# A change to a kernel

A Trainium2 kernel in Tile. Each change is traced through the code before it is run; then its result is given, and at the end why.

## The inputs

From the reference program:

~~~python
D_MODEL = 1024
BATCH = 1
SEQ = 512
DEPTH = 2
CHUNK = 64
HEAD_DIM = 64
N_HEADS_A = 8
N_IDX_HEADS = 8
D_IDX = 64
TOPK_MAX = 256
Q_BLOCK = 128
N_HEADS_B = 8
N_PAST_CHUNKS = 8
BAND = (N_PAST_CHUNKS + 1) * CHUNK
REL_LO = -(CHUNK - 1)
REL_HI = 256
N_REL = REL_HI - REL_LO + 1
ROT_DIM = HEAD_DIM // 4
ROPE_THETA = 500000.0
D_FF = -(-8 * D_MODEL // (3 * 256)) * 256
EPS = 1e-6
W_A = N_HEADS_A * HEAD_DIM
W_B = N_HEADS_B * HEAD_DIM
INDEX_SCALE = (D_IDX ** -0.5) * (N_IDX_HEADS ** -0.5)
IN_SIZES = (W_A, HEAD_DIM, HEAD_DIM, N_IDX_HEADS * D_IDX, D_IDX, N_IDX_HEADS,
            W_B, W_B, W_B, D_MODEL, D_MODEL)
D_IN = sum(IN_SIZES)
kernel_name = 'chunk_causal_hybrid_dsa_band_attention_block'
_drawn_inputs = setup_inputs
def setup_inputs(seed: int = 0) -> dict:
    key = jax.random.key(seed)
    ks = jax.random.split(key, 20)
    f32 = jnp.float32
    D = D_MODEL
    nrm = lambda k, shape, scale: jax.random.normal(k, shape, f32) * scale
    x = nrm(ks[0], (BATCH, SEQ, D), 1.0)
    c = nrm(ks[1], (BATCH, D), 1.0)
    offset = jax.random.randint(ks[2], (BATCH, 1), 0, 4096, dtype=jnp.int32)
    positions = (offset + jnp.arange(SEQ, dtype=jnp.int32)[None, :]).astype(jnp.int32)
    return {
        'x': x,
        'c': c,
        'positions': positions,
        'w_ada': nrm(ks[3], (DEPTH, D, 6 * D), 0.5 * D ** -0.5),
        'b_ada': nrm(ks[4], (DEPTH, 6 * D), 0.02),
        'g_mix': 1.0 + nrm(ks[5], (DEPTH, D), 0.02),
        'w_in': nrm(ks[6], (DEPTH, D, D_IN), D ** -0.5),
        'b_in': nrm(ks[7], (DEPTH, D_IN), 0.02),
        'qn_a': 1.0 + nrm(ks[8], (DEPTH, HEAD_DIM), 0.02),
        'kn_a': 1.0 + nrm(ks[9], (DEPTH, HEAD_DIM), 0.02),
        'qn_b': 1.0 + nrm(ks[10], (DEPTH, HEAD_DIM), 0.02),
        'kn_b': 1.0 + nrm(ks[11], (DEPTH, HEAD_DIM), 0.02),
        'rel_bias': nrm(ks[12], (DEPTH, N_HEADS_B, N_REL), 0.1),
        'w_oa': nrm(ks[13], (DEPTH, W_A, D), W_A ** -0.5),
        'w_ob': nrm(ks[14], (DEPTH, W_B, D), W_B ** -0.5),
        'w_out': nrm(ks[15], (DEPTH, D, D), D ** -0.5),
        'g_ffn': 1.0 + nrm(ks[16], (DEPTH, D), 0.02),
        'w_gu': nrm(ks[17], (DEPTH, D, 2 * D_FF), D ** -0.5),
        'w_down': nrm(ks[18], (DEPTH, D_FF, D), D_FF ** -0.5),
    }
def setup_inputs(seed=0):
    import zlib
    import numpy as np
    out = dict(_drawn_inputs(seed))
    spreads = {}
    factors = {'g_mix': 8.0,
     'b_in': 6.628,
     'qn_a': 8.0,
     'kn_a': 8.0,
     'qn_b': 8.0,
     'kn_b': 8.0,
     'rel_bias': 8.0,
     'g_ffn': 6.64}
    for name, (base, spread) in spreads.items():
        noise = np.random.default_rng([zlib.crc32(name.encode()), seed]).standard_normal(out[name].shape)
        drawn = base * np.exp(spread * noise) if base else spread * noise
        out[name] = jnp.asarray(drawn.astype(out[name].dtype))
    for name, factor in factors.items():
        out[name] = (out[name] * factor).astype(out[name].dtype)
    return out
~~~

## The kernel

This version passes the check below. Parts that the changes do not touch are left out, as marked.

~~~python
import bisect
import heapq
from contextlib import ExitStack
import numpy as np
import concourse.bass as bass
import concourse.tile as tile
from concourse import mybir
from concourse._compat import with_exitstack
F32 = mybir.dt.float32
F32R = mybir.dt.float32r
I32 = mybir.dt.int32
AF = mybir.ActivationFunctionType
OP = mybir.AluOpType
AX = mybir.AxisListType
D = 1024
L = 512
DEPTH = 2
KC = D // 128
TB = L // 128
FF = 2816
FC = FF // 128
# ... lines 22 to 37 left out
TUNE = {
# ... lines 39 to 48 left out
    for _ in gen:
        pass
def weave(main, side, ratio, lead=0.0):
    done, spent, due = False, 0.0, lead
    for cost in main:
        spent += cost
        while not done and spent >= due:
            step = next(side, None)
            if step is None:
                done = True
# ... lines 59 to 104 left out
    def bitcast(self, dt):
        return View(self.tile, self.v, self.how + (("bitcast", (dt,), {}),))
    def to_broadcast(self, shape):
        return View(self.tile, np.broadcast_to(self.v, shape), self.how + (("to_broadcast", (shape,), {}),))
    def rearrange(self, pattern, **sizes):
        return View(self.tile, rearranged(self.v, pattern, sizes), self.how + (("rearrange", (pattern,), sizes),))
    def real(self):
        o = self.tile.get()
        for name, args, kw in self.how:
# ... lines 114 to 131 left out
class StandIn(View):
# ... lines 133 to 139 left out
        self.pool, self.args, self.kw = pool, (list(shape), dt), dict(name=name)
        if tag is not None:
            pass
        self.tag, self.bufs, self.psum, self.made = tag, bufs, psum, None
        self.seen = []
        self.users = []
    def get(self):
        if self.made is None:
            self.made = self.pool.tile(*self.args, **self.kw)
        return self.made
class Node:
    __slots__ = ("i", "eng", "calls", "busy", "lat", "pred", "after", "succ", "port", "kind", "nbytes", "rank", "start", "left",
                 "ready", "done")
class Program:
    def __init__(self, nc):
        self.nodes, self.slots, self.open, self.last = [], {}, None, None
        self.kept, self.idle = {}, False
        self.eng = {"PE": nc.tensor, "DVE": nc.vector, "ACT": nc.scalar, "POOL": nc.gpsimd, "SP": nc.sync}
# ... lines 158 to 161 left out
    def atom(self):
        return Atom(self)
    def in_order(self, *engines):
        self.kept = {e: None for e in engines}
    def node(self, eng):
        n = Node()
        n.i, n.eng, n.calls, n.busy, n.lat = len(self.nodes), eng, [], 0.0, 0.0
        n.pred, n.after, n.succ, n.port, n.kind, n.nbytes = set(), set(), [], False, "", 0
        if self.idle:
            n.kind = "idle"
        self.nodes.append(n)
# ... lines 173 to 177 left out
    def add(self, eng, method, args, kw):
# ... lines 179 to 184 left out
        n.calls.append((method, args, kw))
        writes = [args[0]] if isinstance(args[0], View) else []
        reads = [a for a in args[1:] if isinstance(a, View)]
        for k, a in kw.items():
            if isinstance(a, View):
                (writes if k == "accum_out" else reads).append(a)
        busy, lat, port = cost(eng, method, writes, reads, args, kw)
        n.lat = n.busy + lat
        n.busy += busy
        n.port |= port
        if method == "dma_start":
            w = (writes + reads)[0]
            n.nbytes = 4 * w.v.size
            if w.tile.tag == "wa":
                n.kind = "ada" if self.kept else "sum"
            elif w.tile.tag in ("relw", "kA", "bias"):
                n.kind = "table"
            elif reads:
                n.kind = "copy"
        if eng == "PE" and kw.get("tile_position") is not None:
            n.kind = "tiled"
        for a in reads:
            self.touch(n, a, False)
        for a in writes:
            self.touch(n, a, True)
    def touch(self, n, a, write):
        t = a.tile
        box = a.box()
        if not t.users or t.users[-1] != n.i:
            t.users.append(n.i)
        keep = []
        for (b, m, w) in t.seen:
# ... lines 217 to 223 left out
            keep.append((b, m, w))
        keep.append((box, n.i, write))
        t.seen = keep
    def order(self):
        nodes = self.nodes
        begins = {}
        for tiles in self.slots.values():
            for t in tiles:
                if t.users:
                    begins.setdefault(t.users[0], []).append(t)
# ... lines 234 to 237 left out
        for tiles in self.slots.values():
            used = [t for t in tiles if t.users]
            for k, t in enumerate(used):
                w = AHEAD.get(t.tag, 1)
# ... lines 242 to 244 left out
        for n in nodes:
            if n.eng == "SP":
                if n.kind == "copy":
# ... lines 248 to 250 left out
                if n.kind not in ("ada", "sum"):
                    loads.append(n.i)
# ... lines 253 to 267 left out
        for n in reversed(nodes):
# ... lines 269 to 272 left out
            elif n.eng == "PE":
# ... lines 274 to 276 left out
        port = dma = t = 0.0
        kind = ""
# ... lines 279 to 283 left out
        while len(out) < len(nodes):
# ... lines 285 to 291 left out
            for e in self.eng:
                if free[e] > t or not ripe[e]:
                    continue
                for at, (_, i) in enumerate(ripe[e]):
# ... lines 296 to 299 left out
                    if (n.busy > (0.5 if early else 0.9) or n.kind == "idle") and any(
                            r < t + 0.7 * n.busy and nodes[j].eng == e and nodes[j].rank > n.rank + (0.3 if early else 2.0) for r, j in coming):
                        continue
                    if all(any(f <= t for f, _ in spaces[b.key]) for b in begins.get(i, ())):
# ... lines 304 to 306 left out
                ripe[e].pop(at)
                for b in begins.get(i, ()):
# ... lines 309 to 311 left out
                    b.kw.update(tag=f"{b.tag}{k[1]}", bufs=1)
                n.start = t
                extra = 0.0
                if e == "PE":
                    if t < COLD:
                        extra = n.busy
                    if (n.kind == "tiled") != (kind == "tiled"):
                        extra += 0.21
                    kind = n.kind
                if n.nbytes:
                    dma = max(dma, t + 1.7) + n.nbytes / 340e3
                    n.done = dma + (2.3 if e == "POOL" else LATE.get(n.kind, 0.6))
                else:
                    n.done = t + extra + n.lat
                free[e] = t + extra + n.busy
                heapq.heappush(events, free[e])
                if e == "POOL" and n.port:
                    port = max(port, free[e])
                out.append(i)
                for b in ends.get(i, ()):
                    b.left -= 1
                    b.freed = max(b.freed, n.done)
                    if not b.left:
                        spaces[b.key].append((b.freed + HOP, b.at))
                        heapq.heappush(events, b.freed + HOP)
                for s, data in n.succ:
# ... lines 338 to 340 left out
                    elif m.eng == e:
                        r = free[e] if e == "PE" else n.done
                    else:
                        r = n.done + HOP + (MARGIN if m.eng == "PE" else 0.0)
# ... lines 345 to 348 left out
        return out
    def issue(self):
        def real(a):
            return a.real() if isinstance(a, View) else a
        for i in self.order():
            n = self.nodes[i]
            e = self.eng[n.eng]
            for method, args, kw in n.calls:
                getattr(e, method)(*[real(a) for a in args], **{k: real(a) for k, a in kw.items()})
HOP, MARGIN, COLD, EARLIEST = 0.06, 0.25, 11.0, 20.0
AHEAD = {}
LATE = {"ada": 1.3, "sum": 3.0, "table": 2.0}
EARLY = 5
def cost(eng, method, writes, reads, args, kw):
    n = max(a.free() for a in writes + reads)
    if method == "dma_start":
        return (0.5 if eng == "SP" else 1.2), 2.2, False
    if eng == "PE":
        cols = args[0].free()
        if method == "transpose":
            return 0.108, 0.26, False
        if kw.get("tile_position") is not None:
# ... lines 371 to 376 left out
    if eng == "ACT":
        b = (0.072 if on_psum else 0.095) + 0.845e-3 * n + half
        for k in ("bias", "scale"):
            if isinstance(kw.get(k), View):
                b += 0.09
                break
        if "accum_out" in kw:
            return b + 0.093, b + 0.28, False
        return b, b + 0.095, False
    if eng == "POOL":
# ... lines 387 to 392 left out
    elif method in ("tensor_scalar", "tensor_copy", "memset"):
# ... lines 394 to 400 left out
    if "accum_out" in kw:
        b += 0.07
    return b, b + 0.085, (two or method in ("tensor_scalar", "tensor_copy")) and not on_psum
class Engine:
    def __init__(self, program, name):
        self.program, self.name = program, name
    def __getattr__(self, method):
        def call(*args, **kw):
            if "accum_out" not in kw and method in ("memset",):
                pass
            self.program.add(self.name, method, args, kw)
# ... lines 412 to 422 left out
    def tile(self, shape, dt, name=None, tag=None, bufs=1):
        t = StandIn(self.pool, shape, dt, name, tag, bufs, self.psum)
        if tag is not None:
            same = self.program.slots.setdefault((id(self.pool), tag), [])
            t.key = (id(self.pool), tag)
            same.append(t)
        return t
@with_exitstack
def trunk(ctx, tc, xT_d, c_d, pos_d, wada_d, cols_d, wmisc_d, wy_d, bmisc_d, by_d, wg_d, qk16_d, relb_d, wo_d, wout_d,
          wgu_d, wdn_d, out_d):
    nc = tc.nc
    prog = Program(nc)
    V, S, G, T, Q = (prog.engine(e) for e in ("DVE", "ACT", "POOL", "PE", "SP"))
    const = ctx.enter_context(tc.tile_pool(name="const", bufs=1))
    wts = ctx.enter_context(tc.tile_pool(name="wts", bufs=3))
    work = ctx.enter_context(tc.tile_pool(name="work", bufs=2))
    small = ctx.enter_context(tc.tile_pool(name="small", bufs=4))
    psum = ctx.enter_context(tc.tile_pool(name="psum", bufs=1, space=bass.MemoryType.PSUM))
    const, wts, work, small = (prog.pool(p) for p in (const, wts, work, small))
# ... lines 442 to 445 left out
    UB = {"qA": 8, "kA": 2, "kB": 8, "qB": 4, "vb": 4, "sx": TUNE["sx"], "pt": 8, "wk": 3, "yo": 8}
    PB = {"pj": 4, "s": 2, "t": 1, "y": 1}
    def unit(tag, dt=F32):
        return work.tile([128, 512], dt, name="u_" + tag, tag=tag, bufs=UB[tag])
    def unit4(dt=F32):
        return work.tile([128, TB, 512], dt, name="u_z", tag="z", bufs=1)
    def ps(tag):
        return psum.tile([128, 512], F32, name="p_" + tag, tag=tag, bufs=PB[tag])
# ... lines 454 to 457 left out
        return ps("pj" if spare[0] and every and turn[tag] % every == 0 else tag)
    def sm(tag, w, bufs=4):
        return small.tile([128, w], F32, name="s_" + tag, tag=tag, bufs=bufs)
    HALF = (slice(0, 256), slice(256, 512))
# ... lines 462 to 474 left out
    G.affine_select(idn, idn, pattern=[[1, 128]], compare_op=OP.is_equal, fill=0.0, base=0, channel_multiplier=-1)
    xT = const.tile([128, KC, L], F32, name="xT")
    acc = const.tile([128, L], F32, name="acc")
# ... lines 478 to 494 left out
        p = ps("pj")
# ... lines 496 to 499 left out
        prog.idle = True
        for _ in range(n):
            T.matmul(p[:, 0:128], idn, a[:, 0:128], start=True, stop=True)
        prog.idle = False
# ... lines 504 to 532 left out
        G.tensor_tensor(cs, cs, cs, op=OP.mult)
# ... lines 534 to 550 left out
        V.tensor_scalar(i, r.bitcast(I32), 1, None, op0=OP.logical_shift_right)
        V.tensor_scalar(y.bitcast(I32), i, -1.0, RSQRT_SEED, op0=OP.mult, op1=OP.add)
        for _ in range(3):
# ... lines 554 to 558 left out
    def ada(l, blocks, ws=None):
# ... lines 560 to 574 left out
    pace = [0.0, 0.0]
    def queue_ada(l, blocks):
        pending.extend((l, b) for b in blocks)
    def flush_ada(l, last):
        while any(x == (l, last) for x in pending):
            a, b = pending.pop(0)
            ada(a, [b])
    def tick():
        pace[1] = pace[1] + pace[0] if pending else 0.0
        while pending and pace[1] >= 1.0:
            pace[1] -= 1.0
            a, b = pending.pop(0)
            ada(a, [b])
    def weights(src, n, pool=None):
        tick()
        if apart[0]:
            apart[1] += 1
            own = apart[1] % 4 < 3
            hi = wts.tile([128, 1024], F32R, name="w_hi", tag="wh" if own else "wr", bufs=3)
            lo = wts.tile([128, 1024], F32R, name="w_lo", tag="wl" if own else "wr", bufs=3)
            G.dma_start(hi[:, :n], src)
            S.activation(lo[:, :n], hi[:, :n].bitcast(F32), AF.Copy, scale=-1.0)
            G.dma_start(lo[:, :n], src, accum_op=OP.add)
            return hi, lo
        raw = wts.tile([128, 1024], F32, name="w_raw", tag="wr", bufs=WB["wr"])
        Q.dma_start(raw[:, :n], src)
        hi = wts.tile([128, 1024], F32R, name="w_hi", tag="wh", bufs=WB["wh"])
        S.activation(hi[:, :n], raw[:, :n], AF.Copy)
        lo = wts.tile([128, 1024], F32R, name="w_lo", tag="wl", bufs=WB["wl"])
        if pool is None:
            pool = mode[0]
        e = G if pool and nw[0] % pool == pool - 1 else V
        nw[0] += 1
        e.tensor_tensor(lo[:, :n], raw[:, :n], hi[:, :n].bitcast(F32), op=OP.subtract)
        return hi, lo
    def mm3(p, lhs, rhs, start, stop, **kw):
        (lh, ll), (rh, rl) = lhs, rhs
        with prog.atom():
            T.matmul(p, lh, rh, start=start, stop=False, **kw)
# ... lines 614 to 621 stand in the diff
        return g
    def norm_scale(rb, c):
        nt = (c.stop - c.start) // 128
        pss = ps("t")
        for t in range(nt):
            T.matmul(pss[:, t * 128:(t + 1) * 128], acc[:, c.start + t * 128:c.start + (t + 1) * 128], ones, start=True, stop=True)
        r = sm("rstd", TB, 2)[:, 0:nt]
        V.tensor_scalar(r, pss.rearrange("p (t c) -> p t c", t=TB)[:, 0:nt, 0], 1.0 / D, EPS, op0=OP.mult, op1=OP.add)
        G.tensor_tensor(r, r, nhalf[:, 0:nt], op=OP.pow)
        yield TUNE["nb"]
        pr = ps("t")
        for t in range(nt):
            T.matmul(pr[:, t * 128:(t + 1) * 128], r[:, t:t + 1].to_broadcast([128, 128]), idn, start=True, stop=True)
        S.activation(rb[:, c], pr[:, 0:c.stop - c.start], AF.Copy)
        yield 1.0
    def norm_apply(l, g, shn, rb, hs, ks, c, ts=None, tag="sx"):
        for k in ks:
            hi, lo = hs[k][0][:, c], hs[k][1][:, c]
            t = unit(tag)[:, 0:c.stop - c.start] if ts is None else ts[k][:, c]
            V.scalar_tensor_tensor(t, xT[:, k, c], g[:, k:k + 1], rb[:, c], op0=OP.mult, op1=OP.mult)
            S.activation(hi, t, AF.Identity, bias=modcol(l, shn, k))
            V.scalar_tensor_tensor(lo, t, modcol(l, shn, k), hi.bitcast(F32), op0=OP.add, op1=OP.subtract)
    def tblk(h, t):
        return tuple(a[:, t * 128:(t + 1) * 128] for a in h)
    def y_group(hs, l, g, pp, k0=0, k1=4, ts=range(TB), ws=None):
        spare[0] = False
        for kp in range(k0, k1):
# ... lines 649 to 654 left out
            for j in range(2):
                k = 2 * kp + j
                w = (hi[:, j * 512:(j + 1) * 512], lo[:, j * 512:(j + 1) * 512])
                for t in ts:
                    mm3(pp[t], tblk(hs[k], t), w, k == 0, k == KC - 1)
                    yield 0.65
    def misc_group(hs, l, pm, k0=0, k1=2, ts=range(TB), ws=None):
        for kp in range(k0, k1):
# ... lines 663 to 665 left out
            for j in range(4):
                k = 4 * kp + j
                w = (hi[:, j * 200:(j + 1) * 200], lo[:, j * 200:(j + 1) * 200])
                for t in ts:
                    mm3(pm[t][:, 0:200], tblk(hs[k], t), w, k == 0, k == KC - 1)
                    yield 0.31
    def x_block(w, hs, p, cost=0.65):
        n = len(hs)
        for k in range(n):
            mm3(p, w[k] if isinstance(w, list) else tuple(a[:, k * 128:(k + 1) * 128] for a in w), hs[k], k == 0, k == n - 1)
            yield cost
    def weights_in(src, n, homes):
        raw = wts.tile([128, 1024], F32, name="w_raw", tag="wr", bufs=WB["wr"])
        Q.dma_start(raw[:, :n], src)
        parts = []
        for o, tag in zip(range(0, n, 512), homes):
            c = slice(0, min(512, n - o))
            hi, lo = (work.tile([128, 512], F32R, name=t, tag=t, bufs=2) if t == "relw" else unit(t, F32R) for t in tag)
            S.activation(hi[:, c], raw[:, o:o + c.stop], AF.Copy)
            V.tensor_tensor(lo[:, c], raw[:, o:o + c.stop], hi[:, c].bitcast(F32), op=OP.subtract)
# ... lines 686 to 692 stand in the diff
        sh = [128, TB, n, 16]
        a, b = (unit("sx")[:, 0:TB * n * 16].rearrange("p (t h d) -> p t h d", t=TB, h=n) for _ in range(2))
        z16 = z[:, :, :, 0:16]
        for j in range(2):
            e.tensor_tensor(b[:, :, :, 8 * j:8 * j + 8], z[:, :, :, 8 - 8 * j:16 - 8 * j],
                            sg[:, :, None, 8 * j:8 * j + 8].to_broadcast([128, TB, n, 8]), op=OP.mult)
        e.tensor_tensor(a, z16, cg[:, :, None, :].to_broadcast(sh), op=OP.mult)
        e.tensor_tensor(z16, a, b, op=OP.add)
# ... lines 701 to 703 left out
    def head_scale(z):
        r = sm("hr", TB * H, 1)
        for t in range(TB):
            sq = unit("sx")
            S.activation(sq, z[:, t, :], AF.Square)
# ... lines 709 to 711 left out
    def q_stacks(z, heads, tag, out, cost, off=0):
        for i in range(0, len(heads), 2):
            p = bank("s")
            with prog.atom():
                for t in range(TB):
                    T.transpose(p[:, t * 128:(t + 1) * 128], z[:, t, off + i * 64:off + (i + 2) * 64], idn)
            halves = (slice(0, 64), slice(64, 128))
            for j in range(2):
                out[heads[i + j]] = unit(tag, F32R)
                S.activation(out[heads[i + j]][halves[j]], p[halves[j]], AF.Copy)
            for j in range(2):
                st = out[heads[i + j]]
                V.tensor_tensor(st[halves[1 - j]], p[halves[j]], st[halves[j]].bitcast(F32), op=OP.subtract)
            yield cost
    def k_dup(zs, tag, out, key, cost, colm=None):
        p = bank("s")
        with prog.atom():
            for t in range(TB):
                T.transpose(p[:, t * 128:(t + 1) * 128], zs[t], idn)
        hi, lo = unit(tag, F32R), unit(tag, F32R)
        if colm is None:
            S.activation(hi, p, AF.Copy)
            V.tensor_tensor(lo, p, hi.bitcast(F32), op=OP.subtract)
        else:
            S.activation(hi, p, AF.Copy, scale=colm)
            V.scalar_tensor_tensor(lo, p, colm, hi.bitcast(F32), op0=OP.mult, op1=OP.subtract)
# ... lines 738 to 746 left out
    def attend(l, pairs, qs, ks, vs, add, scale, tag, out, lag):
# ... lines 748 to 754 left out
        for i in range(len(items) + lag + TUNE["av"][l] + 1):
# ... lines 756 to 768 left out
            if late and i >= late[0][0] + TUNE["av"][l]:
                pr = late.pop(0)[1]
                py = ps("y")
# ... lines 772 to 783 left out
            if lag <= i < len(items) + lag:
# ... lines 785 to 787 left out
                pt = bank("t")
# ... lines 789 to 795 left out
    hs = norm_tiles()
    rb = unit("pt")
# ... lines 798 to 829 left out
    def split(raw, n, tag=None, part=1024):
        if tag is None:
            hi = wts.tile([128, 1024], F32R, name="w_hi", tag="wh", bufs=WB["wh"])[:, :n]
            lo = wts.tile([128, 1024], F32R, name="w_lo", tag="wl", bufs=WB["wl"])[:, :n]
        else:
            hi, lo = (unit(tag, F32R)[:, 0:n] for _ in range(2))
        for o in range(0, n, part):
            c = slice(o, min(n, o + part))
            S.activation(hi[:, c], raw[:, c], AF.Copy)
            V.tensor_tensor(lo[:, c], raw[:, c], hi[:, c].bitcast(F32), op=OP.subtract)
        return hi, lo
# ... lines 841 to 851 left out
        p = ps("pj")
# ... lines 853 to 856 left out
        hi, lo = hs[k]
# ... lines 858 to 864 left out
        first, last = k == 0, k == KC - 1
# ... lines 866 to 889 left out
    banks = [ps("pj") for _ in range(2)]
# ... lines 891 to 900 left out
    for k in range(KC):
# ... lines 902 to 935 left out
        if k == 0:
            wg = raw_load(wg_d[0, 0], 1024)
# ... lines 938 to 945 left out
                    pgs[n] = ps("pj")
# ... lines 947 to 951 left out
    for l in range(DEPTH):
# ... lines 953 to 1005 left out
            yield from k_dup(dups(1), "kA", ki, 0, TUNE["st_i"][l])
# ... lines 1007 to 1031 left out
            pp = [ps("pj") for _ in range(TB)]
# ... lines 1033 to 1038 left out
        kq, vb, yb, ya = {}, [], [], []
        def vb_group():
            pp = [ps("pj") for _ in range(TB)]
# ... lines 1042 to 1049 left out
        def rel(h):
            w = (unit("kA") if h // 2 % 2 else
                 work.tile([128, 512], F32, name="relw", tag="relw", bufs=TUNE["relw"]))
# ... lines 1053 to 1081 left out
            pp = [ps("pj") for _ in range(TB)]
# ... lines 1083 to 1094 left out
            yield from k_dup(dups(0), "kA", ka, 0, TUNE["st_a"][l], colA)
# ... lines 1096 to 1109 left out
                p = ps("pj")
# ... lines 1111 to 1119 left out
                p = ps("pj")
# ... lines 1121 to 1137 left out
        pace[0] = TUNE["ada3"] if l == 0 else 0.7
# ... lines 1139 to 1141 left out
        pace[0] = TUNE["ada4"] if l == 0 else 1.1
        weave(chain(out_b(), gate(1, range(8))), branch_a(), TUNE["r4"][l], TUNE["l4"][l])
        mg = []
        pace[0] = TUNE["ada5"] if l == 0 else 1.3
# ... lines 1146 to 1150 left out
            p2 = ps("pj")
# ... lines 1152 to 1164 left out
            p = ps("pj")
# ... lines 1166 to 1169 left out
        for n, homes in ((6, (("pt", "pt"), ("pt", "pt"))), (7, (("kA", "relw"), ("kA", "relw")))):
            ws[n] = weights_in(wout_d[l, n], 1024, homes)
        flush_ada(l, 39)
        g = norm_gain(l, "gffn", "sc_f")
        hs = norm_tiles()
        rb = unit("pt")
        def out_half(c):
            for n in (5, 6, 7):
                p = ps("pj")[:, 0:256]
# ... lines 1179 to 1181 left out
        def norm_half(g, shn, c, ks=range(KC)):
            yield from norm_scale(rb, c)
            norm_apply(l, g, shn, rb, hs, ks, c, hx)
        hx = [unit("qA") for _ in range(KC)]
        run(out_half(HALF[0]))
        weave(out_half(HALF[1]), norm_half(g, "sh_f", HALF[0]), 1.0, TUNE["n1"])
        pace[0] = 0.0
        if l + 1 < DEPTH:
            queue_ada(l + 1, [b for k in range(8) for b in (8 + k, k)] + list(range(16, 24)))
        names = [t for t, n in (("kB", 8), ("qB", 4), ("vb", 4), ("qA", 8), ("wk", 3), ("kB", 8), ("qB", 4),
                                ("vb", 4), ("yo", 1)) for _ in range(n)]
        aa = []
        def a_tiles(f):
            if len(aa) == f:
                aa.append(tuple(unit(names[2 * f + i], F32R) for i in range(2)))
            return aa[f]
        def gate_up(fs, c):
            n = c.stop - c.start
            hc = [(a[:, c], b[:, c]) for a, b in hs]
            for f in fs:
                if f not in wgu:
                    wgu[f] = weights(wgu_d[l, f], 1024)
                p = ps("pj")[:, 0:n]
                yield from x_block(wgu[f], hc, p, 0.65 * n / 512)
                if f < FC:
                    sg = unit("sx")[:, 0:n]
                    S.activation(sg, p, AF.Silu)
                    sgs[f, c.start] = sg
                    a_tiles(f)
                else:
                    f -= FC
                    sg, (hi, lo) = sgs[f, c.start], aa[f]
# ... lines 1214 to 1220 stand in the diff
            V.tensor_tensor(dsh, modcol(l, "sh_f", 4, 4), modcol(l, "sh_f", 0, 4), op=OP.subtract)
            tags = ["pt"] * 7 + ["yo"] * 8 + ["kA"]
# ... lines 1223 to 1240 stand in the diff
            V.tensor_tensor(lo, x, hi.bitcast(F32), op=OP.subtract)
# ... lines 1242 to 1295 stand in the diff
        run(gate_up((0, FC, 1, FC + 1), HALF[1]))
        fast_operands()
        run(gate_up((2, FC + 2), FULL))
        FS = 8
        def down(n, c, ws, f0, f1, home=None):
            p = ps("pj")[:, 0:c.stop - c.start]
            m = 8 if f0 == 0 else 7
            for i, c0 in enumerate(range(f0, f1, m)):
                if i * m == len(ws):
                    src = wdn_d[l, n, :, c0 * 128:(c0 + m) * 128]
                    if home is None:
                        hi, lo = weights(src, m * 128)
                        ws += [(hi[:, o:o + 128], lo[:, o:o + 128]) for o in range(0, m * 128, 128)]
                    else:
                        ws += weights_in(src, m * 128, (home, home))
                for j in range(m):
                    mm3(p, ws[i * m + j],
                        (aa[c0 + j][0][:, c], aa[c0 + j][1][:, c]), c0 + j == f0, c0 + j == f1 - 1)
                    yield 0.65 * (c.stop - c.start) / 512
            residual(p, n, c, "gt_f")
            if f1 == FC:
                if l == DEPTH - 1:
                    Q.dma_start(out_d[:, n, c], xT[:, n, c])
                else:
                    sumsq(n, c)
# ... lines 1321 to 1330 stand in the diff
                    V.tensor_tensor(x, aa[f][0].bitcast(F32), aa[f][1].bitcast(F32), op=OP.add)
                V.tensor_tensor(a[:, HALF[0]], a[:, HALF[1]], a[:, HALF[0]], op=OP.subtract)
                V.tensor_tensor(a[:, HALF[1]], b[:, HALF[1]], a[:, HALF[1]], op=OP.subtract)
# ... lines 1334 to 1340 stand in the diff
        def down_fast(n):
            w = KH * 128
            ga, gb = (wts.tile([128, 1024], F32, name="w_raw", tag="wr", bufs=WB["wr"])[:, 0:w] for _ in range(2))
            s3 = [unit("yo"), unit("yo")]
            ua, ub = (zt[:, 2 * i:2 * i + 2, :].rearrange("p a b -> p (a b)")[:, 0:w] for i in range(2))
            for x, i, o in ((ga, n, 0), (ua, n + 1, 0), (ub, n + 1, w), (gb, n, w)):
                Q.dma_start(x, wdn_d[l, i, :, FS * 128 + o:FS * 128 + o + w])
            def parts(x):
                hi, lo = (t[:, 0:w] for t in operand())
                split(hi, lo, x)
                return [(hi[:, j:j + 128], lo[:, j:j + 128]) for j in range(0, w, 128)]
            def pieces(x):
                ws = []
                for i in range(2):
                    n = min(512, w - 512 * i)
                    hi, lo = (unit("yo", F32R)[:, 0:n] for _ in range(2))
                    split(hi, lo, x[i][:, 0:n])
                    ws += [(hi[:, j:j + 128], lo[:, j:j + 128]) for j in range(0, n, 128)]
                return ws
            def product(p, ws, x, start=True):
                for j in range(KH):
                    mm3(p, ws[j], x[j], start and j == 0, j == KH - 1, skip_group_check=True)
            lower = [[(h[:, HALF[i]], o[:, HALF[i]]) for h, o in aa[f:f + KH]] for f, i in
                     ((FS, 0), (FS + KH, 0), (FS + KH, 1))]
            b11, b21, b22 = lower
            ra, rb, rc, rd, re = (ps(t)[:, 0:256] for t in ("s", "s", "t", "y", "pj"))
            g, c, o = unit("sx"), unit("sx")[:, HALF[0]], None
            w11 = parts(ga)
            V.tensor_tensor(s3[0], ga[:, 0:512], ua[:, 0:512], op=OP.subtract)
            V.tensor_tensor(s3[1][:, 0:w - 512], ga[:, 512:w], ua[:, 512:w], op=OP.subtract)
            V.tensor_tensor(ua, ua, ub, op=OP.add)
            V.tensor_tensor(ga, ua, ga, op=OP.subtract)
            w12 = parts(gb)
            V.tensor_tensor(gb, gb, ga, op=OP.subtract)
            u1 = g[:, HALF[0]]
            product(ra, w11, b11)
            S.activation(u1, ra, AF.Copy)
            product(ra, w12, b21, False)
            residual(ra, n, HALF[0], "gt_f")
            product(re, parts(gb), b22)
            V.tensor_tensor(c, u1, re, op=OP.add)
            product(rb, parts(ga), d2)
            V.tensor_tensor(c, c, rb, op=OP.add)
            V.tensor_tensor(u1, u1, rb, op=OP.add)
            product(rc, pieces(s3), d3)
            V.tensor_tensor(g[:, HALF[1]], u1, rc, op=OP.add)
            product(rd, parts(ua), d1)
            V.tensor_tensor(c, c, rd, op=OP.add)
            residual(c, n, HALF[1], "gt_f")
            V.tensor_tensor(g[:, HALF[1]], g[:, HALF[1]], rd, op=OP.add)
            w22 = parts(ub)
            if l == DEPTH - 1 and n == 6:
                residual(g[:, HALF[1]], 7, HALF[1], "gt_f")
                residual(u1, 7, HALF[0], "gt_f")
                Q.dma_start(out_d[:, 6, :], xT[:, 6, :])
                Q.dma_start(out_d[:, 7, HALF[1]], xT[:, 7, HALF[1]])
                product(rc, w22, d4, False)
                residual(rc, 7, HALF[0], "gt_f")
                Q.dma_start(out_d[:, 7, HALF[0]], xT[:, 7, HALF[0]])
                return
            product(rc, w22, d4, False)
            V.tensor_tensor(u1, u1, rc, op=OP.add)
            residual(g, n + 1, FULL, "gt_f")
            for i in (n, n + 1):
                if l == DEPTH - 1:
                    Q.dma_start(out_d[:, i, :], xT[:, i, :])
# ... lines 1407 to 1419 stand in the diff
            run(down(n, FULL, [], FS, FC))
        for n in pairs:
            down_fast(n)
        for n in range(pairs[-1] + 2, 7 if l + 1 == DEPTH else 6):
            run(down(n, FULL, [], FS, FC))
        if l + 1 < DEPTH:
            flush_ada(l + 1, 23)
            pace[0] = 0.0
            g = norm_gain(l + 1, "gmix", "sc_m")
            hs_next, rb = norm_tiles(), unit("pt")
        ws, w6 = [], []
        if l + 1 < DEPTH:
            run(down(6, HALF[0], w6, FS, FC, ("yo", "yo")))
        if l + 1 == DEPTH:
            if pairs[-1] < 6:
                run(down(7, HALF[0], ws, FS, FC))
                run(down(7, HALF[1], ws, FS, FC))
            break
        run(down(7, HALF[0], ws, FS, FC))
        hs, l0 = hs_next, l
        def norm_next(c):
            yield from norm_scale(rb, c)
            norm_apply(l0 + 1, g, "sh_m", rb, hs, range(KC), c, None, "pt")
        weave(chain(down(6, HALF[1], w6, FS, FC), down(7, HALF[1], ws, FS, FC)), norm_next(HALF[0]), 1.0, TUNE["n3"])
        pp = [ps("pj") for _ in range(TB)]
        wq, wz = {}, {}
        pm = [ps("s"), ps("s"), None, ps("y")]
        weave(chain(y_group(hs, l + 1, 0, pp, 0, 2, (0, 1), wq), misc_group(hs, l + 1, pm, 0, 1, (0, 1), wz)),
              norm_next(HALF[1]), 1.0, TUNE["n4"])
        pm[2] = ps("t")
        run(y_group(hs, l + 1, 0, pp, 0, 2, (2, 3), wq))
        run(misc_group(hs, l + 1, pm, 0, 1, (2, 3), wz))
        run(misc_group(hs, l + 1, pm, 1, 2, range(TB), wz))
        run(y_group(hs, l + 1, 0, pp, 2, 4, (0, 1), wq))
        run(y_group(hs, l + 1, 0, pp, 2, 4, (2, 3), wq))
    prog.issue()
def layout(x, c, positions, w_ada, b_ada, g_mix, w_in, b_in, qn_a, kn_a, qn_b, kn_b, rel_bias, w_oa, w_ob, w_out,
           g_ffn, w_gu, w_down):
    a = {}
    a["xT"] = x[0].reshape(L, KC, 128).transpose(2, 1, 0)
    a["c"] = c
    a["pos"] = positions[0].reshape(TB, 128).T
    a["wada"] = w_ada.reshape(DEPTH, D, 48, 128).transpose(0, 2, 3, 1)
    qa, ka, va, qi, ki, wi, qb, kb, vb, ga, gb = (0, 512, 576, 640, 1152, 1216, 1224, 1736, 2248, 2760, 3784)
    misc = np.r_[ka:ka + 64, ki:ki + 64, va:va + 64, wi:wi + 8]
    a["wmisc"] = w_in[:, :, misc].reshape(DEPTH, KC, 128, 200).transpose(0, 2, 1, 3).reshape(DEPTH, 128, KC * 200)
# ... lines 1466 to 1477 left out
    one = np.ones((DEPTH, 16), qn_a.dtype)
# ... lines 1479 to 1505 left out
~~~

## The check

Each version is built for the chip and then run in the instruction-level simulator with its race detector on. The run must end, and the outputs must be finite and agree with the reference within bounds. A version can fail by a data race, a semaphore race, a deadlock, NaN or inf, wrong values, a read of memory that it has not written, or a refusal by the build. The simulator fills memory that was never written with NaN and refuses most reads of bytes that still belong to an earlier tile. Tile gives a tile its slot at its first write; tiles of one tag take their slots in the order in which the code first writes them, while other ready work may be reordered; a deadlock over slots is found when the kernel is built. The race detector takes semaphore waits and drains, with what follows from them, as order. Queue order serves between TensorE's matmuls and transposes, except in the row-tile case below; on another engine it does not order a compute instruction's write after an earlier compute instruction's read, whatever the distance. It also counts as data races, when nothing orders them, two engines on one PSUM bank and 32-partition quadrant, reads included; two matmuls from different row tiles of one tiling mode into one bank and quadrant; and two Pool instructions in which different Q7 cores both read or both write the same 16 partitions, the cores being counted from each operand's start partition. A wait on an engine's compute instruction covers its earlier compute instructions. Most reads of SBUF or PSUM bytes last written under another tensor's name are refused, padding included.

## Change 1, to the kernel above

~~~diff
--- before.py
+++ after.py
@@ -614,8 +614,8 @@
             T.matmul(p, lh, rl, start=False, stop=False, **kw)
             T.matmul(p, ll, rh, start=False, stop=stop, **kw)
     def norm_tiles():
-        return [(work.tile([128, 512], F32R, name="h_hi", tag="hh", bufs=KC),
-                 work.tile([128, 512], F32R, name="h_lo", tag="hl", bufs=KC)) for k in range(KC)]
+        pairs = [work.tile([128, 2, 512], F32R, name="h_hl", tag="hh", bufs=KC) for k in range(KC)]
+        return [(p[:, 0, :], p[:, 1, :]) for p in pairs]
     def norm_gain(l, nm, scn):
         g = sm("g", KC, 2)
         V.scalar_tensor_tensor(g, modcol(l, scn, 0, KC), 1.0, col(l, nm), op0=OP.add, op1=OP.mult)
@@ -686,7 +686,7 @@
             parts += [(hi[:, i:i + 128], lo[:, i:i + 128]) for i in range(0, c.stop, 128)]
         return parts
     def bias(src, off, n):
-        b = work.tile([128, 512], F32, name="bias", tag="bias", bufs=1)[:, 0:n]
+        b = work.tile([128, 512], F32, name="bias", tag="bias", bufs=2)[:, 0:n]
         Q.dma_start(b, bass.AP(tensor=src.tensor, offset=src.offset + off, ap=[[0, 128], [1, n]]))
         return b
     def rope(z, n, cg, sg, e):
@@ -1214,7 +1214,7 @@
                     V.tensor_tensor(sg, sg, p, op=OP.mult)
                     S.activation(hi[:, c], sg, AF.Copy)
                     V.tensor_tensor(lo[:, c], sg, hi[:, c].bitcast(F32), op=OP.subtract)
-        b11, b21, b22 = ([(a[:, c], b[:, c]) for a, b in hs[k:k + 4]] for k, c in ((0, HALF[0]), (4, HALF[0]), (4, HALF[1])))
+        b11, b21, b22 = ([h.tile[:, :, c] for h, _ in hs[k:k + 4]] for k, c in ((0, HALF[0]), (4, HALF[0]), (4, HALF[1])))
         t1, t2, t3, t4 = [], [], [], []
         def fast_operands():
             dsh = sm("dsh", 4, 1)
@@ -1223,18 +1223,20 @@
             for k in range(4):
                 a, b = hx[k], hx[k + 4]
                 sh = modcol(l, "sh_f", k + 4)
-                V.tensor_tensor(a[:, HALF[0]], a[:, HALF[1]], a[:, HALF[0]], op=OP.subtract)
+                V.tensor_tensor(a[:, HALF[0]], a[:, HALF[0]], a[:, HALF[1]], op=OP.subtract)
                 V.scalar_tensor_tensor(a[:, HALF[1]], b[:, HALF[1]], dsh[:, k:k + 1], a[:, HALF[1]], op0=OP.add,
                                        op1=OP.subtract)
-                V.scalar_tensor_tensor(b[:, HALF[1]], b[:, HALF[1]], sh, a[:, HALF[0]], op0=OP.add, op1=OP.subtract)
-                V.scalar_tensor_tensor(b[:, HALF[0]], b[:, HALF[0]], sh, b[:, HALF[1]], op0=OP.add, op1=OP.subtract)
+                V.scalar_tensor_tensor(b[:, HALF[1]], b[:, HALF[1]], sh, a[:, HALF[0]], op0=OP.add, op1=OP.add)
+                V.scalar_tensor_tensor(b[:, HALF[0]], b[:, HALF[1]], sh, b[:, HALF[0]], op0=OP.subtract, op1=OP.subtract)
                 for x, (u, v) in ((a, (t1, t3)), (b, (t4, t2))):
-                    hi, lo = (unit(tags.pop(0), F32R) for _ in range(2))
-                    S.activation(hi, x, AF.Copy)
-                    S.activation(lo, hi.bitcast(F32), AF.Copy, scale=-1.0)
-                    G.dma_start(lo, x, accum_op=OP.add)
-                    u.append((hi[:, HALF[0]], lo[:, HALF[0]]))
-                    v.append((hi[:, HALF[1]], lo[:, HALF[1]]))
+                    both = [unit(tags.pop(0), F32R) for _ in range(2)]
+                    for w, c in zip(both, HALF):
+                        S.activation(w[:, HALF[0]], x[:, c], AF.Copy)
+                    for w, c in zip(both, HALF):
+                        S.activation(w[:, HALF[1]], w[:, HALF[0]].bitcast(F32), AF.Copy, scale=-1.0)
+                        G.dma_start(w[:, HALF[1]], x[:, c], accum_op=OP.add)
+                    for w, y in zip(both, (u, v)):
+                        y.append(w.rearrange("p (s c) -> p s c", s=2))
         zt = unit4()
         def split(hi, lo, x):
             S.activation(hi, x, AF.Copy)
@@ -1242,54 +1244,76 @@
         def operand():
             return (wts.tile([128, 1024], F32R, name="w_hi", tag="wh", bufs=WB["wh"]),
                     wts.tile([128, 1024], F32R, name="w_lo", tag="wl", bufs=WB["wl"]))
-        def gate_up_fast(f):
+        def gate_up_fast(f, finish):
             tick()
+            A, B = slice(0, 512), slice(512, 1024)
             wg = wts.tile([128, 1024], F32, name="w_raw", tag="wr", bufs=WB["wr"])
             wu = zt[:, 2 * (f % 2):2 * (f % 2) + 2, :].rearrange("p a b -> p (a b)")
             Q.dma_start(wg, wgu_d[l, f])
+            s3 = work.tile([128, 512], F32, name="bias", tag="bias", bufs=2)
+            Q.dma_start(s3, wgu_d[l, f][:, A])
             Q.dma_start(wu, wgu_d[l, FC + f])
-            A, B = slice(0, 512), slice(512, 1024)
+            G.dma_start(wu[:, A], wgu_d[l, FC + f][:, B], accum_op=OP.add)
+            G.dma_start(s3, wgu_d[l, FC + f][:, A], accum_op=OP.add)
             w0 = operand()
-            split(w0[0][:, A], w0[1][:, A], wg[:, A])
-            s3 = work.tile([128, 512], F32, name="bias", tag="bias", bufs=1)
-            V.tensor_tensor(s3, wg[:, A], wu[:, A], op=OP.subtract)
-            V.tensor_tensor(wu[:, A], wu[:, A], wu[:, B], op=OP.add)
-            V.tensor_tensor(wg[:, A], wu[:, A], wg[:, A], op=OP.subtract)
-            split(w0[0][:, B], w0[1][:, B], wg[:, A])
+            split(*w0, wg)
+            V.tensor_tensor(wg[:, A], wu[:, A], wg[:, A], op=OP.add)
             w1 = operand()
-            split(w1[0][:, A], w1[1][:, A], s3)
-            split(w1[0][:, B], w1[1][:, B], wg[:, B])
-            V.tensor_tensor(wg[:, B], wg[:, B], wg[:, A], op=OP.subtract)
+            S.activation(w1[0][:, A], wg[:, A], AF.Copy, scale=-1.0)
+            V.scalar_tensor_tensor(w1[1][:, A], wg[:, A], -1.0, w1[0][:, A].bitcast(F32), op0=OP.mult, op1=OP.subtract)
+            split(w1[0][:, B], w1[1][:, B], wu[:, A])
+            V.tensor_tensor(wg[:, B], wg[:, B], wg[:, A], op=OP.add)
             w2 = operand()
-            split(*w2, wu)
+            split(w2[0][:, A], w2[1][:, A], s3)
+            split(w2[0][:, B], w2[1][:, B], wu[:, B])
             w3 = tuple(work.tile([128, 512], F32R, name=t, tag=t, bufs=2) if t == "relw" else unit(t, F32R)
                        for t in (("relw", "relw") if f % 2 else ("kA", "pt")))
             split(*w3, wg[:, B])
             def product(p, w, o, x, start):
                 for j in range(4):
-                    mm3(p, tuple(a[:, o + j * 128:o + (j + 1) * 128] for a in w), x[j], start and j == 0, j == 3,
-                        skip_group_check=True)
-            ra, rb, rc, rd = (ps(t)[:, 0:256] for t in (("pj", "pj", "pj", "pj") if f % 2 else ("s", "s", "t", "y")))
+                    hi, lo = (a[:, o + j * 128:o + (j + 1) * 128] for a in w)
+                    with prog.atom():
+                        T.matmul(p, hi, x[j], start=start and j == 0, stop=False, skip_group_check=True)
+                        T.matmul(p[:, HALF[0]], lo, x[j][:, 0, :], start=False, stop=j == 3, skip_group_check=True)
+            def folded(out, x):
+                V.tensor_tensor(out, x[:, HALF[0]], x[:, HALF[1]], op=OP.add)
+            px, py, pv = (ps(t) for t in (("pj", "pj", "pj") if f % 2 else ("s", "s", "t")))
             g, u = unit("sx"), unit("sx")
-            product(ra, w0, 0, b11, True)
-            S.activation(g[:, HALF[1]], ra, AF.Copy)
-            product(rb, w0, 512, t2, True)
-            V.tensor_tensor(g[:, HALF[1]], g[:, HALF[1]], rb, op=OP.add)
-            product(rc, w1, 0, t3, True)
-            V.tensor_tensor(u[:, HALF[1]], g[:, HALF[1]], rc, op=OP.add)
-            product(ra, w1, 512, b21, False)
-            S.activation(g[:, HALF[0]], ra, AF.Silu)
-            product(rd, w2, 0, t1, True)
-            V.tensor_tensor(u[:, HALF[1]], u[:, HALF[1]], rd, op=OP.add)
-            product(rc, w2, 512, t4, False)
-            V.tensor_tensor(u[:, HALF[0]], g[:, HALF[1]], rc, op=OP.add)
-            product(rd, w3, 0, b22, False)
-            V.tensor_tensor(g[:, HALF[1]], g[:, HALF[1]], rd, op=OP.add)
-            S.activation(g[:, HALF[1]], g[:, HALF[1]], AF.Silu)
-            V.tensor_tensor(u, u, g, op=OP.mult)
-            hi, lo = a_tiles(f)
-            S.activation(hi, u, AF.Copy)
-            V.tensor_tensor(lo, u, hi.bitcast(F32), op=OP.subtract)
+            product(px, w0, 0, b11, True)
+            S.activation(g, px, AF.Copy)
+            product(py, w0, 512, b21, True)
+            V.tensor_tensor(g, g, py, op=OP.add)
+            folded(g[:, HALF[0]], g)
+            S.activation(g[:, HALF[0]], g[:, HALF[0]], AF.Silu)
+            finish()
+            product(px, w1, 0, t2, False)
+            S.activation(acc, px, AF.Copy)
+            product(pv, w1, 512, t1, True)
+            product(px, w2, 0, t3, False)
+            S.activation(u, px, AF.Copy)
+            V.tensor_tensor(u, u, pv, op=OP.add)
+            folded(u[:, HALF[1]], u)
+            def rest():
+                product(px, w2, 512, t4, False)
+                product(pv, w3, 0, b22, False)
+                folded(u[:, HALF[0]], px)
+                V.tensor_tensor(acc, acc, pv, op=OP.add)
+                folded(g[:, HALF[1]], acc)
+                S.activation(g[:, HALF[1]], g[:, HALF[1]], AF.Silu)
+                V.scalar_tensor_tensor(u, u, -1.0, g, op0=OP.mult, op1=OP.mult)
+                hi, lo = a_tiles(f)
+                S.activation(hi, u, AF.Copy)
+                if f in (FS - 1, FC - 1):
+                    V.tensor_tensor(lo, u, hi.bitcast(F32), op=OP.subtract)
+                else:
+                    S.activation(lo, hi.bitcast(F32), AF.Copy, scale=-1.0)
+                    G.dma_start(lo, u, accum_op=OP.add)
+            return rest
+        def fast_blocks(fs):
+            rest = lambda: None
+            for f in fs:
+                rest = gate_up_fast(f, rest)
+            rest()
         wgu, sgs = {}, {}
         wgu[FC + 1] = weights_in(wgu_d[l, FC + 1], 1024, (("vb", "vb"), ("vb", "vb")))
         weave(gate_up((0, FC, 1, FC + 1), HALF[0]), norm_half(g, "sh_f", HALF[1]), 1.0, TUNE["n2"])
@@ -1321,10 +1345,13 @@
         KH = (FC - FS) // 2
         d1, d2, d3, d4 = [], [], [], []
         def down_operands():
-            homes = ["hh", "hl"] * 8 + ["pt"] * 8 + ["kA"] * 2 + ["yo"] * 2
+            homes = ["hh"] * 8 + ["pt"] * 4 + ["kA"] + ["yo"]
             def home():
                 t = homes.pop(0)
-                return work.tile([128, 512], F32R, name="h_" + t, tag=t, bufs=KC) if t in ("hh", "hl") else unit(t, F32R)
+                if t == "hh":
+                    p = work.tile([128, 2, 512], F32R, name="h_hl", tag="hh", bufs=KC)
+                    return p[:, 0, :], p[:, 1, :]
+                return unit(t, F32R), unit(t, F32R)
             for k in range(KH):
                 a, b = (unit("sx"), unit("sx")) if k % 2 else (zt[:, k % 4, :], zt[:, k % 4 + 1, :])
                 for x, f in ((a, FS + k), (b, FS + KH + k)):
@@ -1334,7 +1361,7 @@
                 V.tensor_tensor(b[:, HALF[1]], b[:, HALF[1]], a[:, HALF[0]], op=OP.subtract)
                 V.tensor_tensor(b[:, HALF[0]], b[:, HALF[0]], b[:, HALF[1]], op=OP.subtract)
                 for x, (u, v) in ((a, (d1, d3)), (b, (d4, d2))):
-                    hi, lo = home(), home()
+                    hi, lo = home()
                     split(hi, lo, x)
                     u.append((hi[:, HALF[0]], lo[:, HALF[0]]))
                     v.append((hi[:, HALF[1]], lo[:, HALF[1]]))
@@ -1407,13 +1434,11 @@
                 else:
                     sumsq(i)
         pace[0] = len(pending) / 53.6
-        for f in range(3, FS):
-            gate_up_fast(f)
+        fast_blocks(range(3, FS))
         flush_ada(l, 47)
         for n in range(8):
             run(down(n, FULL, [], 0, FS))
-        for f in range(FS, FC):
-            gate_up_fast(f)
+        fast_blocks(range(FS, FC))
         pairs = ((4,), (4,6))[l]
         down_operands()
         for n in range(pairs[0]):
~~~

### Trace

1. Hunks in order.
 - `norm_tiles`: tag "hh" becomes [128, 2, 512] with 8 slots, and "hl" disappears from it.
 - `bias`: tag "bias" goes from 1 to 2 slots.
 - `b11, b21, b22`: become [128, 2, 256] views of the paired tiles.
 - `fast_operands`: signs change for t1 and t4, and each operand becomes one tile holding hi in columns 0:256 and lo in 256:512.
 - `gate_up_fast`: new DMA accumulates, new weight signs, wide PSUM tiles `px, py, pv`, use of `acc`, and a deferred `rest`. `fast_blocks` drives it.
 - `down_operands`: `home` returns pairs.
 - The calls: `fast_blocks(range(3, FS))` and `fast_blocks(range(FS, FC))`.

2. Tile sizes. Before, hh and hl took 8×2 KiB each. Now hh takes 8×4 KiB, so the sum is unchanged. The "bias" tag adds 2 KiB, and both printed users say bufs=2. The total cannot be formed from the printed lines; growth is small.

3. Homes. KH = (22−8)/2 = 7, so `home()` is called 14 times. The list holds 8 + 4 + 1 + 1 = 14 entries. Pairs from pt use 8 slots, kA 2 and yo 2, as before. In `fast_operands`, 4×2×2 = 16 tags are popped from 7 + 8 + 1 = 16. Both counts close.

4. Do the new signs compute the same products? Write W11|W12 for `wg`, W21|W22 for `wu`, and primes for negated up weights.
 - `a[:, HALF[0]]` = a0 − a1 = −T1, and `a[:, HALF[1]]` = T3.
 - `b[:, HALF[1]]` = b1 + sh − T1 = T2, using the new a0 with `op1=OP.add`.
 - `b[:, HALF[0]]` = T2 − sh − b0, the negative of the old t4.

 The overwritten half is read only after its new value is meant: b0 reads the new b1, and old b0 is in1 of the same instruction.

5. Weights. The Pool DMAs give `wu[:, A]` = W21 + W22 and `s3` = W11 + W21. `wg[:, A]` becomes their sum W21 + W22 + W11, stored in `w1` A with scale −1. `wg[:, B]` = W12 + that sum. With W21' = −W21 these are the old s3, S2 and S4, while S1 and W22 appear unnegated against the negated t1 and t4. The result `u` is therefore −up, and `V.scalar_tensor_tensor(u, u, -1.0, g, ...)` restores it. The algebra closes.

 `split(*w0, wg)` reads W11|W12 before `wg[:, A]` is overwritten in program order; Tile tracks that write after read. Each accumulate follows the plain load to the same tile, so Tile orders it by the completion semaphore, which is the ordering the Trainium skill's DMA page asks for in front of an accumulate.

6. PSUM products. The hi matmul writes 512 columns: 0:256 from x_hi, 256:512 from x_lo. The lo matmul adds to 0:256. The first has `start=start and j == 0`, covering the whole bank, so no unset column is accumulated. `start=False` on later px products adds to it, as intended. The moving operand is [128, 2, 256] against a 2-D output of 512; the counts agree, and no printed line settles whether the builder wants equal ranks.

7. Banks by trip. f=3 takes pj×3, f=4 takes s, s, t, and f=5 takes pj×3. rest(3) runs inside trip 4, between `py` of 4 and the second px product of 4, so at trip 5 at most one older pj set is live and it is already spent. pj has 4 slots and s has 2; f=8 starts on s, s, t and f=21 ends on pj. No bank is claimed twice.

8. Can slots cycle? w2(4) may reuse the slot of w2(3), needed by rest(3). rest(3) needs w2(3), w3(3), px and pv of trip 3, none produced by w2(4). So it can run first, and the program's own ordering places ready work by slot space. The values of `WB` and `TUNE["sx"]` are left out. No cycle is visible.

9. `acc`. Does a norm still need it? `norm_scale` for both halves precedes trip 3, and `sumsq` is called only when f1 == FC, after the fast blocks. Trip f+1 writes `acc` after `finish()` has read it in code order. The initialising body of `sumsq` is left out.

10. Operand legality on VectorE, call by call.
 - `V.tensor_tensor(g, g, py)`: one PSUM input.
 - `V.tensor_tensor(u, u, pv)`: one.
 - `folded(g[:, HALF[0]], g)`, `folded(u[:, HALF[1]], u)` and `folded(g[:, HALF[1]], acc)`: both inputs in SBUF, starting at partition 0.
 - `folded(u[:, HALF[0]], px)`: here `x` is `px = ps(...)`, so the instruction is tensor_tensor(u, px[:, 0:256], px[:, 256:512]).

 Both tensor inputs of the last are in PSUM. Is one of them copied first? No: `px` after `product(px, w2, 512, t4, False)` goes straight into `folded`, and the `S.activation(u, px, ...)` copy belongs to an earlier state. The Trainium skill's PSUM page allows a VectorE instruction at most one tensor input from PSUM, and says that a second is read as zeros without an error.

11. Consequence. This instruction is emitted for every f from 3 to 21 in both layers, on every schedule. If the builder enforces the rule, it refuses the kernel. If it does not and the simulator follows the chip, up-half 0 loses W_hi·x_lo, the F32R residue of the activations; the result stays finite and slightly off. If neither models it, the numbers are right. Nothing printed shows which.

12. Remaining places. `if f in (FS - 1, FC - 1)` uses VectorE, and otherwise lo = −hi + u by an accumulate DMA; both give u − hi. `a_tiles(f)` in `rest` is called in rising f, so `len(aa) == f` holds, and the last `rest()` runs before `down` reads aa[7] or aa[21].

13. Weighing. Algebra, slot counts, banks and the order of `acc` hold. The one fault that no line closes is `folded(u[:, HALF[0]], px)`, a VectorE operand pair that the hardware rules exclude, present on every schedule and met at build time if checked. The forecast is a refusal by the build, with a lost low-order term or a silent pass as the alternatives.

Verdict before the run: the build refuses it (chance of passing: 32 in 100).

### Result

The version was refused by the build.

~~~text
AssertionError: tensor_tensor: in0 and in1 cannot both be in PSUM; an instruction reads at most one non-scalar input from PSUM (copy one to SBUF first)
  line 1527, in kernel: trunk(tc, *args, out)
  line 1480, in trunk: prog.issue()
  line 357, in issue: getattr(e, method)(*[real(a) for a in args], **{k: real(a) for k, a in kw.items()})
~~~

## Trying a fix

Step 10 already found it: the refused `tensor_tensor` is `folded(u[:, HALF[0]], px)`, whose in0 and in1 are the two halves of `px`. The repair copies one half into `u[:, HALF[0]]`, dead by then. The other `folded` calls read SBUF only.

~~~diff
--- before.py
+++ after.py
@@ -1297,5 +1297,6 @@
                 product(px, w2, 512, t4, False)
                 product(pv, w3, 0, b22, False)
-                folded(u[:, HALF[0]], px)
+                S.activation(u[:, HALF[0]], px[:, HALF[0]], AF.Copy)
+                V.tensor_tensor(u[:, HALF[0]], u[:, HALF[0]], px[:, HALF[1]], op=OP.add)
                 V.tensor_tensor(acc, acc, pv, op=OP.add)
                 folded(g[:, HALF[1]], acc)
~~~

The addition now reads one input from SBUF and one from PSUM, and its wait on the copy keeps ScalarE and VectorE apart on the bank. `u[:, HALF[1]]` was folded before and stays intact. No tile or slot is added. The earlier wide matmuls were issued before the refusal, so their shapes were accepted. What remains is a fault later in the build, such as SBUF space, or a numerical or race fault that the refusal hid; a pass is likelier than not. Chance of passing: 72 in 100.

The patched version was refused by the build.

~~~text
ValueError: Not enough space for pool "small" with 5.875 kb per partition, max_allocated=0 in MemoryType.SB. There was 4.21875 kb per partition left
  Pool allocated at kernel.py:439
  line 1528, in kernel: trunk(tc, *args, out)
~~~

### A second try, on top of the first

The first try's fault is gone: issuing got past the paired PSUM read, and a fault that it hid now shows. Pool "small" needs 5.875 KiB per partition and 4.21875 KiB is left, so 1.65625 KiB is missing. The change trades eight "hh" and eight "hl" slots of 2 KiB for eight "hh" slots of 4 KiB, which is even. Its one printed growth is "bias", raised from bufs=1 to bufs=2: 512 float32 columns, 2 KiB. With one slot 6.21875 KiB would remain, 0.34375 KiB more than needed. A repair has to free at least 1.65625 KiB. Both printed "bias" users return to one slot together, because they share the tag; the accumulated `s3` stays. Shrinking another tag would touch tiles whose lifetimes rest on left-out counts.

~~~diff
--- before.py
+++ after.py
@@ -687,5 +687,5 @@
         return parts
     def bias(src, off, n):
-        b = work.tile([128, 512], F32, name="bias", tag="bias", bufs=2)[:, 0:n]
+        b = work.tile([128, 512], F32, name="bias", tag="bias", bufs=1)[:, 0:n]
         Q.dma_start(b, bass.AP(tensor=src.tensor, offset=src.offset + off, ap=[[0, 128], [1, n]]))
         return b
@@ -1251,5 +1251,5 @@
             wu = zt[:, 2 * (f % 2):2 * (f % 2) + 2, :].rearrange("p a b -> p (a b)")
             Q.dma_start(wg, wgu_d[l, f])
-            s3 = work.tile([128, 512], F32, name="bias", tag="bias", bufs=2)
+            s3 = work.tile([128, 512], F32, name="bias", tag="bias", bufs=1)
             Q.dma_start(s3, wgu_d[l, f][:, A])
             Q.dma_start(wu, wgu_d[l, FC + f])
~~~

The 2 KiB returned exceed the missing 1.65625 KiB. With one slot the load of `s3` for the next trip waits for the `split` that reads the current one; that split needs nothing from the next trip, so no cycle over slots arises. The remaining risk is what both refusals hid: a race around the accumulating DMAs or the wide PSUM products, or wrong values. The algebra traced in steps 4 and 5 holds, so a pass is likelier than not. Chance of passing: 73 in 100.

The patched version passed the check.

The run confirms both patches: the pair no longer lies in PSUM, and the pools fit. The patched version was not run on a chip. Together the patches cure both faults, though neither was tested without the other in a passing run. The second gives up the extra "bias" slot and with it the overlap of the next `s3` load with the reading of the current one; that the one slot causes no cycle rested partly on the left-out `WB`.

## Why change 1 failed

The first deciding rule, at most one non-scalar input from PSUM, is in the message, and the Trainium skill's PSUM page states it too, for VectorE tensor inputs. The printed `tensor_tensor` calls of the kernel before the change keep to it, as in `V.tensor_tensor(u[:, HALF[0]], g[:, HALF[1]], rc, op=OP.add)`.

The second rule is one of space. A tag takes its largest tile times its slots in every partition, whether or not the slots are in use together, and all SBUF pools share one partition's bytes. Before the change `bufs=1` on "bias" left the last pool enough. The pool that is refused need not be the one that grew: here "work" grew and "small" was turned away.

On a chip. The build refuses this version, so no program exists and nothing reaches a chip.

The trace in hindsight. The forecast of a refusal was right, and step 10 found the call that the first message names, by asking of each `folded` call where `x` lives.

Step 2 had the second fault in hand and set it aside with "growth is small": the 2 KiB that it counted for "bias" was more than the kernel had to spare. So step 13 is false in "The one fault that no line closes": the failing version also did not fit.

Step 9 is false in "`sumsq` is called only when f1 == FC": the loop that ends `down_fast` also has `sumsq(i)`, with no f1 there. That call also follows the fast blocks, so the step's conclusion stands.

The first result settles step 11: the builder enforces the rule. It also settles step 6's doubt over a [128, 2, 256] moving operand against 512 output columns, because such products must be issued before the first `folded` on `px`. The pass bears out steps 4, 5 and 7, and shows for the patched version that the slots do not cycle, which step 8 could not close without `WB` and `TUNE["sx"]`, and that `acc` is free, which step 9 left partly open.

To carry over. When a change adds a helper that feeds two slices of one argument to a VectorE `tensor_tensor`, check at every call whether the argument is an SBUF or a PSUM tile: two PSUM tensor inputs are refused. When it also adds a slot to a tag, treat the added bytes as an open risk until the total is known, however small they look.
